# A change to a kernel

A Trainium2 kernel in raw Bass. Each change is traced through the code before it is run; then its result is given, and at the end why.

## The inputs

From the reference program:

~~~python
D_MODEL = 2048
BATCH = 1
SEQ = 512
DEPTH = 1
CTX_LEN = 256
GRID_W = 64
MIX_WIDTH = D_MODEL
A_WIDTH = MIX_WIDTH // 2
A_HEADS = 8
A_HEAD_DIM = A_WIDTH // A_HEADS
A_CHUNK = 128
B_WIDTH = MIX_WIDTH - A_WIDTH
B_HEADS = 8
B_HEAD_DIM = B_WIDTH // B_HEADS
HALF_B = B_HEADS // 2
B_CHUNK = 64
D_FF = 4 * D_MODEL
IN_COLS = 2 * A_WIDTH + 5 * B_WIDTH
EPS = 1e-6
kernel_name = "hybrid_gmlp_hgrn2_dit_layer"
_drawn_inputs = setup_inputs
def setup_inputs(seed: int = 0) -> dict:
    key = jax.random.key(seed)
    ks = jax.random.split(key, 19)
    nrm = jax.random.normal
    d = D_MODEL
    return {
        "x": nrm(ks[0], (BATCH, SEQ, d), jnp.float32),
        "c": nrm(ks[1], (BATCH, d), jnp.float32),
        "ctx": nrm(ks[2], (BATCH, CTX_LEN, d), jnp.float32),
        "c_ctx": nrm(ks[3], (d,), jnp.float32),
        "w_ada": nrm(ks[4], (DEPTH, d, 6 * d), jnp.float32) * d ** -0.5,
        "b_ada": 0.02 * nrm(ks[5], (DEPTH, 6 * d), jnp.float32),
        "norm1_gain": 1.0 + 0.05 * nrm(ks[6], (DEPTH, d), jnp.float32),
        "w_in": nrm(ks[7], (DEPTH, d, IN_COLS), jnp.float32) * d ** -0.5,
        "gmlp_w_s": nrm(ks[8], (DEPTH, A_HEADS, A_CHUNK, A_CHUNK), jnp.float32) * A_CHUNK ** -0.5,
        "gmlp_b_s": 1.0 + 0.05 * nrm(ks[9], (DEPTH, A_HEADS, A_CHUNK), jnp.float32),
        "gmlp_v_gain": 1.0 + 0.05 * nrm(ks[10], (DEPTH, A_HEADS, A_HEAD_DIM), jnp.float32),
        "hgrn_lb_logits": 0.1 * nrm(ks[11], (DEPTH + 1, 2, B_WIDTH), jnp.float32),
        "hgrn_o_gain": 1.0 + 0.05 * nrm(ks[12], (DEPTH, B_HEADS, B_HEAD_DIM), jnp.float32),
        "w_out": nrm(ks[13], (DEPTH, MIX_WIDTH, d), jnp.float32) * MIX_WIDTH ** -0.5,
        "norm2_gain": 1.0 + 0.05 * nrm(ks[14], (DEPTH, d), jnp.float32),
        "w_ff1": nrm(ks[15], (DEPTH, d, D_FF), jnp.float32) * d ** -0.5,
        "w_ff2": nrm(ks[16], (DEPTH, D_FF, d), jnp.float32) * D_FF ** -0.5,
        "final_gain": 1.0 + 0.05 * nrm(ks[17], (d,), jnp.float32),
    }
def setup_inputs(seed=0):
    import zlib
    import numpy as np
    out = dict(_drawn_inputs(seed))
    spreads = {}
    factors = {'ctx': 4.505,
     'c_ctx': 4.182,
     'gmlp_b_s': 3.442,
     'gmlp_v_gain': 3.547,
     'hgrn_lb_logits': 3.096,
     'hgrn_o_gain': 4.019}
    for name, (base, spread) in spreads.items():
        noise = np.random.default_rng([zlib.crc32(name.encode()), seed]).standard_normal(out[name].shape)
        drawn = base * np.exp(spread * noise) if base else spread * noise
        out[name] = __import__('jax').numpy.asarray(drawn.astype(out[name].dtype))
    for name, factor in factors.items():
        out[name] = (out[name] * factor).astype(out[name].dtype)
    return out
~~~

## The kernel

This version passes the check below. Parts that the changes do not touch are left out, as marked.

~~~python
from contextlib import ExitStack
import concourse.bass as bass
from concourse import mybir
F32 = mybir.dt.float32
F32R = mybir.dt.float32r
U8 = mybir.dt.uint8
ACT = mybir.ActivationFunctionType
ALU = mybir.AluOpType
AX = mybir.AxisListType
P = 128
D = 2048
KT = D // P
SEQ, CTX = 512, 256
TT, CT = SEQ // P, CTX // P
HEADS = 8
ROWS, GRID_W = 8, 64
# ... lines 17 to 19 left out
UNIT = 1024
# ... lines 21 to 29 left out
U_OUT = U_GV + 16
U_MLP = U_OUT + 32
# ... lines 32 to 34 left out
def build(nc, ctx_x, x, w_stream, w_ada, cols, small, masks, bs_row, final_row, ws_t, out):
    with ExitStack() as stack:
# ... lines 37 to 47 left out
        w_hi = fixed("w_hi", [P, 2, UNIT], F32R)
        w_lo = fixed("w_lo", [P, 2, UNIT], F32R)
        r1 = where[0]
        h_hi = fixed("h_hi", [P, KT, SEQ], F32R)
        h_lo = fixed("h_lo", [P, KT, SEQ], F32R)
        ada1_w = nc.alloc_sbuf_tensor_at("ada1_w", [P, 4, 4096], F32, offset=r1)
        junk = nc.alloc_sbuf_tensor_at("junk", [P, D], F32, offset=r1)
        ident = fixed("ident", [P, P])
        ones = fixed("ones", [P, 8])
        mask = fixed("mask", [P, LEVELS, P], U8)
        col = fixed("col", [P, 192])
        cs = fixed("cs", [P, KT, 2])
        mod1 = fixed("mod1", [P, 2, KT, 2])
        mod2 = fixed("mod2", [P, 4, KT])
# ... lines 62 to 64 left out
        stat = fixed("stat", [P, 64])
# ... lines 66 to 74 left out
        lbl = fixed("lbl", [P, 2, 2 * HEADS])
# ... lines 76 to 111 left out
        gv = work("gv", 0, [P, 2, TT, 512])
        g1_row = work("g1_row", 48, [P, D])
        g2_row = work("g2_row", 56, [P, D])
        g_tmp = work("g_tmp", 64, [P, 2, 512])
        x_res = work("x_res", 68, [P, TT, D])
# ... lines 117 to 120 left out
        relu_sb = work("relu_sb", 0, [P, 2, SEQ])
        hid_sb = work("hid_sb", 4, [P, 2, SEQ])
        fin_row = work("fin_row", 8, [P, D])
        x_norm = work("x_norm", 16, [P, TT, D])
        hid_hi = work("hid_hi", 16, [P, HT, SEQ], F32R)
        hid_lo = work("hid_lo", 32, [P, HT, SEQ], F32R)
        prep_tmp2 = work("prep_tmp2", 0, [P, 2, SEQ])
        bank = [stack.enter_context(nc.psum_tensor(f"bank{i}", [P, 512], F32)) for i in range(8)]
        def sem(name):
# ... lines 130 to 135 stand in the diff
        ada1_rows, ada1_cols = sem("ada1_rows"), sem("ada1_cols")
# ... lines 137 to 143 stand in the diff
        cgate_read, c_step, c_kd_ready = sem("cgate_read"), sem("c_step"), sem("c_kd_ready")
        c_turned, c_ktok_ready, c_state_done, s_ctx_ready = sem("c_turned"), sem("c_ktok_ready"), sem("c_state_done"), sem("s_ctx_ready")
        vt_made, v_turned = sem("vt_made"), sem("v_turned")
        v_read, proj_read = sem("v_read"), sem("proj_read")
        gate_step, scan_ready = sem("gate_step"), sem("scan_ready")
        scores_done, scores_merged, level_ready, tot_ready = sem("scores_done"), sem("scores_merged"), sem("level_ready"), sem("tot_ready")
        decayed = sem("decayed")
        k_turned, ktok_ready, kv_done, states_ready = sem("k_turned"), sem("ktok_ready"), sem("kv_done"), sem("states_ready")
        o_done, o_root, o_rstd, o_ready, o_turned, head_out = sem("o_done"), sem("o_root"), sem("o_rstd"), sem("o_ready"), sem("o_turned"), sem("head_out")
        ada_landed = [sem(f"ada_landed{i}") for i in range(2)]
        ada_summed, ada_colsum, mod2_made, mod2_step = sem("ada_summed"), sem("ada_colsum"), sem("mod2_made"), sem("mod2_step")
        row_done, row_read = sem("row_done"), sem("row_read")
        u_read, gv_read = sem("u_read"), sem("gv_read")
        gv_step, gv_root, gv_ready, ws_landed = sem("gv_step"), sem("gv_root"), sem("gv_ready"), sem("ws_landed")
        gv_rstd, mixed_head = sem("gv_rstd"), sem("mixed_head")
        mixed_step, mix_a_ready = sem("mixed_step"), sem("mix_a_ready")
# ... lines 160 to 165 stand in the diff
        @block.sync
        def _(sp):
            def load_ada1(i, s, first):
# ... lines 169 to 174 stand in the diff
                    for t in range(CT):
                        sp.dma_start(ctx_tok[:, t], ctx_x[t * P:(t + 1) * P, :]).then_inc(ctx_landed, 16)
            with sp.Fori(1, KT // 4) as i:
                for s in range(4):
                    load_ada1(i, s, False)
            def load_unit(q, r, first=False):
                if not first:
                    sp.wait_ge(lo_done, 4 * (q - 1) + r + 1)
                sp.dma_start(raw[:, r], w_stream[bass.ds(4 * q + r, 1)].rearrange("a p n -> (a p) n")).then_inc(raw_landed[r], 16)
            def load_ada2(n, m, dst=ada_w):
                if not (isinstance(n, int) and n == 0 and m < 2):
                    sp.wait_ge(ada_summed, 16 * n + 2 * m - 2)
                src = w_ada[2 * m * P:(2 * m + 2) * P, bass.ds(4096 + 512 * n, 512)]
                sp.dma_start(dst[:, m % 2], src.rearrange("(t p) c -> p t c", p=P)).then_inc(ada_landed[m % 2], 16)
            for r in range(4):
                load_unit(0, r, True)
            sp.wait_ge(sumsq, CT)
            for t in range(TT):
                sp.dma_start(x_tok[:, t], x[t * P:(t + 1) * P, :]).then_inc(x_landed, 16)
# ... lines 194 to 198 left out
            sp.wait_ge(c_kd_ready, 2 * HEADS)
# ... lines 200 to 211 left out
            sp.wait_ge(mod2_made, 12)
            sp.dma_start(ws[:], ws_t).then_inc(ws_landed, 16)
            sp.dma_start(bs[:], bs_row.partition_broadcast(P)).then_inc(ws_landed, 16)
            for t in range(TT):
                sp.dma_start(x_res[:, t], x[t * P:(t + 1) * P, :]).then_inc(x_res_landed, 16)
# ... lines 217 to 229 left out
            sp.wait_ge(mod2_made, 16)
            sp.dma_start(fin_row[:], final_row.partition_broadcast(P)).then_inc(fin_landed, 16)
# ... lines 232 to 234 left out
            for t in range(TT):
                sp.wait_ge(fin_ready, t + 1)
                sp.dma_start(out[t * P:(t + 1) * P, :], x_res[:, t]).then_inc(stored, 16)
            sp.wait_ge(stored, 16 * TT)
        @block.gpsimd
        def _(pool):
            def lo_unit(q, r):
                pool.wait_ge(hi_done, 4 * q + r + 1)
                pool.tensor_tensor(w_lo[:, r % 2], raw[:, r], w_hi[:, r % 2].bitcast(F32), ALU.subtract).then_inc(lo_done, 1)
# ... lines 244 to 246 left out
            for r in range(2):
                lo_unit(DVE_CUTS // 4, r)
            pool.wait_ge(lo_done, DVE_CUTS + 4 * HEADS)
            for r in (2, 3):
                lo_unit(DVE_CUTS // 4 + HEADS, r)
            with pool.Fori(DVE_CUTS // 4 + HEADS + 1, UNITS // 4) as q:
                for r in range(4):
# ... lines 254 to 263 stand in the diff
            def hi_unit(q, r, static=False):
                if not (static and q == 0 and r < 2):
                    act.wait_ge(unit_used, 4 * q + r - 1)
                act.wait_ge(raw_landed[r], 16 * q + 16)
                act.activation(w_hi[:, r % 2], raw[:, r], ACT.Copy).then_inc(hi_done, 1)
            def hi_next(u0, q, j):
                hi_unit(q + (u0 // 4 + (j + 2) // 4), (j + 2) % 4)
            def roots(n0, count, width, wait_for=True):
                for t in range(count):
                    act.wait_ge(sumsq, n0 + t + 1)
                act.activation(stat[:, n0:n0 + count], stat[:, n0:n0 + count], ACT.Sqrt, bias=stat[:, 63:64], scale=1.0 / width).then_inc(root, 1)
            def prep(n0, count, ntok, hi, s, b):
                for i in range(count):
                    n = n0 + i
                    kt = n % KT
                    act.wait_ge(turned, n + 1)
                    act.activation(hi[:, kt], bank[4 + n % 4][:, 0:ntok], ACT.Identity, bias=b(kt), scale=s(kt)).then_inc(prep_hi, 1)
            act.wait_ge(ones_ready, 2)
            act.wait_ge(ctx_landed, 16 * CT)
            for t in range(CT):
                if t:
                    act.wait_ge(sumsq, t)
                act.activation(x_tok[:, 0], ctx_tok[:, t], ACT.Square, accum_out=stat[:, t:t + 1]).then_inc(sumsq, 1)
# ... lines 287 to 290 left out
            for g in range(4):
                act.activation(ada1_row[0:2, g], bank[g][0:2, :], ACT.Copy).then_inc(ada1_rows, 1)
            act.wait_ge(mod1_step, 2)
            def prep_ctx(n0, count):
                prep(n0, count, CTX, c_hi, lambda k: mod1[:, 1, k, 1:2], lambda k: mod1[:, 0, k, 1:2])
            prep_ctx(0, 6)
            for j in range(16):
                hi_next(U_CTX_V, 0, j)
                if j < 5:
                    prep_ctx(6 + 2 * j, 2)
                if j in (2, 3, 4, 5):
                    t = j - 2
                    act.wait_ge(x_landed, 16 * TT)
                    if t:
                        act.wait_ge(sumsq, CT + t)
                    act.activation(junk[:], x_tok[:, t], ACT.Square, accum_out=stat[:, 2 + t:3 + t]).then_inc(sumsq, 1)
                if j == 5:
                    roots(2, TT, D)
                if j >= 8:
                    prep(KT + 2 * (j - 8), 2, SEQ, h_hi, lambda k: mod1[:, 1, k, 0:1], lambda k: mod1[:, 0, k, 0:1])
                if j % 8 == 7:
# ... lines 312 to 318 stand in the diff
            def c_head_act(h, first):
                for j in range(4):
                    hi_next(U_CTX_HEADS, h, j)
                    if j % 2 == 1:
                        d = j // 2
# ... lines 324 to 329 stand in the diff
            c_head_act(0, True)
            with act.Fori(1, HEADS) as h:
                c_head_act(h, False)
            def v_out(i):
                act.wait_ge(v_turned, i + 1)
                act.activation(v_lat[:, :, (4 + i) * P:(5 + i) * P], bank[(0, 1, 2, 4)[i]][:].rearrange("p (c v) -> p c v", v=P), ACT.Copy).then_inc(v_read, 1)
            for j in range(16):
                hi_next(U_V, 0, j)
                if j == 0:
                    c_ktok_out(HEADS - 1)
                if j == 7:
                    for t in range(TT):
                        act.wait_ge(unit_used, U_V + j + 1)
                        act.activation(v_lat[:, t, 0:512], bank[t][:], ACT.Copy).then_inc(v_read, 1)
                if j > 8 and j % 2 == 1:
# ... lines 345 to 347 left out
                    act.wait_ge(unit_used, U_V + j + 1)
                    act.activation(v_cols[:, i % 2].rearrange("p (c r) -> p c r", r=ROWS), bank[4 + i][:].rearrange("p (r c) -> p c r", c=GRID_W),
                                   ACT.Copy).then_inc(vt_made, 1)
                if j in (12, 14):
                    v_out((j - 12) // 2)
            def scan_act(h, part):
                if part == 0:
                    act.wait_ge(k_turned, h + 1)
                    for d in range(2):
                        act.activation(ktok[:, 3 * d:3 * d + 3], bank[7 - d][:, 0:384].rearrange("p (a b) -> p a b", b=P), ACT.Copy).then_inc(ktok_ready, 1)
                if part == 1:
                    act.wait_ge(o_done, h + 1)
                    for c in range(TT):
                        act.activation(score[:, c], bank[6][:, c * P:(c + 1) * P], ACT.Square, accum_out=stat[:, 16 + c:17 + c]).then_inc(o_root, 1)
                    act.wait_ge(o_root, 5 * h + TT)
                    act.activation(stat[:, 16:20], stat[:, 16:20], ACT.Sqrt, bias=stat[:, 63:64], scale=1.0 / P).then_inc(o_root, 1)
# ... lines 364 to 367 left out
            def head_act(h, u0, scanned, first, scan_of):
                for j in range(8):
# ... lines 370 to 374 left out
                    if j == 1:
                        act.wait_ge(unit_used, 8 * h + (u0 + j + 1))
                        if not first:
                            act.wait_ge(scores_done, 8 * (h - 1) + 1)
                        act.activation(straight(q_sb[:], scanned), permuted(bank[0][:], scanned), ACT.Copy).then_inc(proj_read, 1)
                    if j in (3, 5):
                        d = j // 2 - 1
                        act.wait_ge(unit_used, 8 * h + (u0 + j + 1))
                        act.activation(straight(sig[:, d], scanned), permuted(bank[1 + d][:], scanned), ACT.Sigmoid).then_inc(proj_read, 1)
                    if j == 7:
                        act.wait_ge(unit_used, 8 * h + (u0 + j + 1))
# ... lines 386 to 394 left out
            for j in range(16):
# ... lines 396 to 398 left out
                if j % 2 == 1:
                    act.wait_ge(unit_used, U_GU + j + 1)
                    act.activation(mix[:, j // 2], bank[(j // 2) % 4][:], ACT.Gelu_apprx_tanh).then_inc(u_read, 1)
            def gate_row_out(g, row):
                for c in range(4):
                    act.wait_ge(row_done, 4 * g + c + 1)
                    act.activation(row[:, c * 512:(c + 1) * 512], bank[4 + c][:], ACT.Copy).then_inc(row_read, 1)
            def gv_roots(c):
                act.wait_ge(gv_step, 8 * (c + 1))
                act.activation(stat[:, 20:36], stat[:, 20:36], ACT.Sqrt, bias=stat[:, 63:64], scale=1.0 / P).then_inc(gv_root, 1)
            def gv_out(c, t):
                act.wait_ge(unit_used, U_GV + 8 * c + 8)
                act.activation(gv[:, c, t], bank[4 * c + t][:], ACT.Gelu_apprx_tanh).then_inc(gv_read, 1)
            for j in range(16):
                hi_next(U_GV, 0, j)
                if j == 3:
                    act.wait_ge(head_out, HEADS)
                    gate_row_out(0, g1_row)
                if j == 7:
                    for t in range(TT):
# ... lines 419 to 424 stand in the diff
                    act.wait_ge(mix_a_ready, 4)
                if i == 12:
                    act.wait_ge(mix_a_ready, 8)
                act.activation(h_hi[:, kt], mix[:, kt], ACT.Copy).then_inc(split_hi, 1)
            act.wait_ge(head_out, HEADS)
            act.wait_ge(unit_used, U_OUT)
            for i in range(4):
                split(i)
            for t in range(TT):
                gv_out(1, t)
                if t % 2 == 1:
                    split(3 + t)
                    split(4 + t)
            for j in range(32):
# ... lines 439 to 456 stand in the diff
                act.wait_ge(hid_made, HT * b + t + 1)
                act.activation(hid_hi[:, t], hid_sb[:, t % 2], ACT.Copy).then_inc(hid_hi_made, 1)
            def mlp_act(b):
                for j in range(32):
# ... lines 461 to 467 stand in the diff
                mlp_act(b)
            for j in range(32):
                if j < 30:
                    hi_next(U_MLP, 8 * (BLOCKS - 1), j)
                if j < 16 and j % 2 == 1:
                    hid_act(BLOCKS - 1, j // 2)
            for t in range(TT):
                act.wait_ge(ff2_added, 16 * (BLOCKS - 1) + 12 + t + 1)
                act.activation(junk[:], x_res[:, t], ACT.Square, accum_out=stat[:, 10 + t:11 + t]).then_inc(sumsq, 1)
                act.wait_ge(sumsq, 10 + t + 1)
                act.activation(stat[:, 10 + t:11 + t], stat[:, 10 + t:11 + t], ACT.Sqrt, bias=stat[:, 63:64], scale=1.0 / D).then_inc(root, 1)
        @block.vector
        def _(dve):
# ... lines 481 to 487 stand in the diff
            for i in range(2):
                dve.tensor_tensor(lbt[:, 1 + i], lbl[:, i], lbt[:, 0], ALU.subtract).then_inc(lb_step, 1)
            dve.wait_ge(lb_exp, 1)
            dve.tensor_tensor(lbt[:, 0], lbt[:, 1], lbt[:, 2], ALU.add).then_inc(lb_ready, 1)
            dve.wait_ge(lb_ready, 2)
            dve.reciprocal(lbt[:, 0], lbt[:, 0]).then_inc(lb_ready, 1)
            dve.wait_ge(lb_ready, 3)
            dve.tensor_tensor(lb[:].rearrange("p a b -> p (a b)"), lbt[:, 2], lbt[:, 0], ALU.mult).then_inc(lb_ready, 1)
            dve.wait_ge(lb_ready, 4)
            dve.tensor_scalar(oml[:], lb[:], -1.0, 1.0, ALU.mult, ALU.add).then_inc(lb_ready, 1)
            def norm_rows(n_root, n0, count, dst, src, n_normed):
                dve.wait_ge(root, n_root)
                dve.reciprocal(stat[:, n0:n0 + count], stat[:, n0:n0 + count]).then_inc(rstd, 1)
                dve.wait_ge(rstd, n_root)
                for t in range(count):
                    dve.tensor_scalar(dst[:, t], src[:, t], stat[:, n0 + t:n0 + t + 1], None, ALU.mult).then_inc(normed, 1)
            def prep(n0, count, ntok, tmp, hi, lo, s, b):
                for i in range(count):
                    n = n0 + i
                    kt = n % KT
                    dve.wait_ge(prep_hi, n + 1)
                    if n >= 2:
                        dve.wait_ge(prep_lo, n - 1)
                    dve.tensor_scalar(tmp[:, n % 2, 0:ntok], bank[4 + n % 4][:, 0:ntok], s(kt), b(kt), ALU.mult, ALU.add).then_inc(prep_h, 1)
                    dve.wait_ge(prep_h, n + 1)
                    dve.tensor_tensor(lo[:, kt], tmp[:, n % 2, 0:ntok], hi[:, kt].bitcast(F32), ALU.subtract).then_inc(prep_lo, 1)
# ... lines 514 to 518 left out
            dve.tensor_tensor(mod1[:].rearrange("p a k c -> p (a k) c"), bank[7][:, 0:64].rearrange("p (a c) -> p a c", c=2),
                              B1_COL.unsqueeze(2).to_broadcast([P, 32, 2]), ALU.add).then_inc(mod1_ready, 1)
            dve.wait_ge(mod1_ready, 1)
            dve.tensor_scalar(mod1[:, 1], mod1[:, 1], 1.0, None, ALU.add).then_inc(mod1_step, 1)
            dve.wait_ge(mod1_step, 1)
            dve.tensor_tensor(mod1[:, 1], mod1[:, 1], N1_COL.unsqueeze(2).to_broadcast([P, KT, 2]), ALU.mult).then_inc(mod1_step, 1)
# ... lines 525 to 528 left out
            dve.wait_ge(prep_lo, 2 * KT)
            def cut(h, i):
                dve.wait_ge(hi_done, 4 * h + (DVE_CUTS + i + 1))
                dve.tensor_tensor(w_lo[:, i % 2], raw[:, (DVE_CUTS + i) % 4], w_hi[:, i % 2].bitcast(F32), ALU.subtract).then_inc(lo_done, 1)
# ... lines 533 to 603 left out
            def meet(L):
                for dst, first, step in ((k_meet, 0, 3), (q_meet, 1, 1)):
                    dims = [[4 * SEQ, P], [2 * L, SEQ // (2 * L)], [step * SEQ + L, 2]] + ([[1, L]] if L > 1 else [])
                    src = bass.AP(kq, first * SEQ, dims)
                    if L == 1:
                        dst = dst[:].rearrange("p (b two) -> p b two", two=2)
                    else:
                        dst = dst[:].rearrange("p (b two l) -> p b two l", two=2, l=L)
# ... lines 612 to 620 left out
            def grow(h, i):
                L = 1 << (i - 1)
# ... lines 623 to 662 left out
            def head_result(h, scanned):
                dve.wait_ge(o_turned, h + 1)
                dve.wait_ge(proj_read, 4 * h + 4)
                dst = mix[:, bass.ds(h + 8, 1)].rearrange("p a t -> p (a t)")
                src, g = bank[7][:], g_sb[:]
                if scanned:
                    dst, g = (a.rearrange("p (r c) -> p c r", c=GRID_W) for a in (dst, g))
                    src = src.rearrange("p (c r) -> p c r", r=ROWS)
# ... lines 671 to 722 left out
            def mixing(c):
                for i in range(4):
# ... lines 725 to 730 left out
                    dve.scalar_tensor_tensor(g_tmp[:, i % 2].rearrange("p (n t) -> p n t", t=P), bank[4 * c + i][:].rearrange("p (n t) -> p n t", t=P),
                                             VG_COL[:, h:h + 1], bs[:, h].unsqueeze(1).to_broadcast([P, TT, P]), ALU.mult, ALU.add).then_inc(mixed_step, 1)
                    dve.wait_ge(mixed_step, h + 1)
                    dve.tensor_tensor(mix[:, h], mix[:, h], g_tmp[:, i % 2], ALU.mult).then_inc(mix_a_ready, 1)
# ... lines 735 to 739 left out
            def split(i):
                kt = (i + 8) % KT
                dve.wait_ge(split_hi, i + 1)
                dve.tensor_tensor(h_lo[:, kt], mix[:, kt], h_hi[:, kt].bitcast(F32), ALU.subtract).then_inc(split_lo, 1)
# ... lines 744 to 755 left out
            dve.wait_ge(x_res_landed, 16 * TT)
            dve.wait_ge(row_read, 4)
            def first_residual(c):
                for t in range(TT):
                    n = 4 * c + t
                    dve.wait_ge(out_done, 3 * c + t + 1) if t < 3 else dve.wait_ge(unit_used, U_OUT + 8 * (c + 1))
                    if n >= 2:
                        dve.wait_ge(x_res_ready, n - 1)
                    dve.tensor_tensor(g_tmp[:, n % 2], bank[4 * (c % 2) + t][:], g1_row[:, c * 512:(c + 1) * 512], ALU.mult).then_inc(out_tmp, 1)
                    dve.wait_ge(out_tmp, n + 1)
                    dve.tensor_tensor(x_res[:, t, c * 512:(c + 1) * 512], x_res[:, t, c * 512:(c + 1) * 512], g_tmp[:, n % 2], ALU.add).then_inc(x_res_ready, 1)
# ... lines 767 to 773 left out
            first_residual(1)
            ada2_late(13, 5, 8)
            ada2_take(13, 7)
            ada2_late(14, 0, 8)
            first_residual(2)
            ada2_take(14, 3)
# ... lines 780 to 788 stand in the diff
                if not (isinstance(b, int) and b == 0 and t < 2):
                    dve.wait_ge(hid_ready, HT * b + t - 1)
                dve.tensor_tensor(hid_sb[:, t % 2], relu_sb[:, t % 2], relu_sb[:, t % 2], ALU.mult).then_inc(hid_made, 1)
                dve.wait_ge(hid_hi_made, HT * b + t + 1)
                dve.tensor_tensor(hid_lo[:, t], hid_sb[:, t % 2], hid_hi[:, t].bitcast(F32), ALU.subtract).then_inc(hid_ready, 1)
            def second_residual(b, c, t):
                n = 4 * c + t
                dve.wait_ge(ff2_done, 12 * b + (3 * c + t + 1)) if t < 3 else dve.wait_ge(unit_used, 32 * b + (U_MLP + 16 + 4 * (c + 1)))
                if not (isinstance(b, int) and b == 0 and n < 2):
                    dve.wait_ge(ff2_added, 16 * b + n - 1)
                dve.tensor_tensor(g_tmp[:, n % 2], bank[4 * (1 - c % 2) + t][:], g2_row[:, c * 512:(c + 1) * 512], ALU.mult).then_inc(ff2_tmp, 1)
                dve.wait_ge(ff2_tmp, 16 * b + n + 1)
                dve.tensor_tensor(x_res[:, t, c * 512:(c + 1) * 512], x_res[:, t, c * 512:(c + 1) * 512], g_tmp[:, n % 2], ALU.add).then_inc(ff2_added, 1)
            def mlp_dve(b):
                for t in range(HT):
                    hid(b, t)
                if isinstance(b, int) and b == 0:
# ... lines 806 to 813 left out
            for t in range(TT):
                dve.wait_ge(root, 4 + t)
                dve.reciprocal(stat[:, 10 + t:11 + t], stat[:, 10 + t:11 + t]).then_inc(rstd, 1)
                dve.wait_ge(rstd, 4 + t)
                dve.scalar_tensor_tensor(x_res[:, t], x_res[:, t], stat[:, 10 + t:11 + t], fin_row[:], ALU.mult, ALU.mult).then_inc(fin_ready, 1)
        @block.tensor
        def _(pe):
            pe.wait_ge(cs_ready, 1)
            for k in range(KT):
                pe.wait_ge(ada1_landed[k % 4], 16 * (k // 4) + 16)
                for g in range(8):
                    mm = pe.matmul(bank[g][0:2, :], cs[:, k], ada1_w[:, k % 4, g * 512:(g + 1) * 512], start=(k == 0), stop=(k == KT - 1))
                mm.then_inc(ada1_used if k < KT - 1 else ada1_done, 1)
            pe.wait_ge(ada1_rows, 8)
            for j in range(32):
                mm = pe.transpose(bank[7][:, 2 * j:2 * j + 2], ada1_row[0:2, j // 4, (j % 4) * P:(j % 4 + 1) * P], ident[0:2, 0:2])
            mm.then_inc(ada1_cols, 1)
            def prep(n0, count, src, ntile, n_normed):
# ... lines 832 to 839 stand in the diff
                        mm = pe.transpose(bank[4 + n % 4][:, t * P:(t + 1) * P], src[:, t, kt * P:(kt + 1) * P], ident[:])
                    mm.then_inc(turned, 1)
            pe.wait_ge(mod1_ready, 1)
            prep(0, 6, ctx_tok, CT, CT)
            def tall(r, half, dst, hi, lo, between=(None, None)):
                for k in range(8):
                    if k % 4 == 0 and between[k // 4] is not None:
                        between[k // 4]()
                    kt = 8 * half + k
                    wh, wl = w_hi[:, r % 2, k * P:(k + 1) * P], w_lo[:, r % 2, k * P:(k + 1) * P]
                    pe.matmul(dst, wh, hi[:, kt], start=(kt == 0), stop=False)
                    pe.matmul(dst, wh, lo[:, kt], start=False, stop=False)
                    mm = pe.matmul(dst, wl, hi[:, kt], start=False, stop=(kt == KT - 1))
                return mm
            def wide(r, kts, first, last, banks, hi, lo, tokens, wait_tile=None):
                mms = []
                for k in range(2):
                    if wait_tile is not None:
                        wait_tile(k)
                    for t, b in enumerate(banks):
                        xh, xl = tokens(hi, kts[k], t), tokens(lo, kts[k], t)
                        wh, wl = w_hi[:, r % 2, k * 512:(k + 1) * 512], w_lo[:, r % 2, k * 512:(k + 1) * 512]
# ... lines 862 to 869 left out
            for j in range(16):
                pe.wait_ge(lo_done, U_CTX_V + j + 1)
                c, i = j // 8, j % 8
                if c == 0:
                    pe.wait_ge(prep_lo, 2 * i + 2)
                mm, _ = wide(j % 4, (2 * i, 2 * i + 1), i == 0, i == 7, bank[2 * c:2 * c + 2], c_hi, c_lo, raster)
                mm.then_inc(unit_used, 1)
# ... lines 877 to 880 left out
            def c_turn(h):
                pe.wait_ge(c_kd_ready, 2 * h + 2)
                for d in range(2):
                    for t in range(CT):
                        mm = pe.transpose(bank[6][:, (2 * d + t) * P:(2 * d + t + 1) * P], c_kd[:, d, t * P:(t + 1) * P], ident[:])
                mm.then_inc(c_turned, 1)
            def c_states(h):
                pe.wait_ge(c_ktok_ready, h + 1)
                for d in range(2):
                    for t in range(CT):
                        mm = pe.matmul(bank[7][:, d * P:(d + 1) * P], c_ktok[:, 2 * d + t], v_ctx[:, t, bass.ds(P * h, P)], start=(t == 0), stop=(t == CT - 1))
                mm.then_inc(c_state_done, 1)
            def c_head_pe(h, first):
                for j in range(4):
                    pe.wait_ge(lo_done, 4 * h + (U_CTX_HEADS + j + 1))
                    d = j // 2
                    if j % 2 == 0 and not first:
                        pe.wait_ge(cgate_read, 2 * h - 1 + d)
                    if j == 2 and not first:
                        c_turn(h - 1)
# ... lines 901 to 908 stand in the diff
            def ada2_colsum(n, b=7, acc=ada_acc):
                pe.wait_ge(ada_summed, 16 * n + 16)
                for i in range(4):
                    mm = pe.matmul(bank[b][:, 508 + i:509 + i], acc[:, i * P:(i + 1) * P], ones[:, 0:1], start=True, stop=True)
                mm.then_inc(ada_colsum, 1)
            V_BANK = (0, 1, 2, 4)
            def v_turn_pe(i):
                pe.wait_ge(vt_made, i + 1)
                pe.wait_ge(v_read, 4)
                for c in range(TT):
                    mm = pe.transpose(bank[V_BANK[i]][:, c * P:(c + 1) * P], v_cols[:, i % 2, c * P:(c + 1) * P], ident[:])
                mm.then_inc(v_turned, 1)
            for j in range(16):
                pe.wait_ge(lo_done, U_V + j + 1)
# ... lines 923 to 931 left out
                mm.then_inc(unit_used, 1)
# ... lines 933 to 1031 left out
            def gate_row(g):
                for c in range(4):
                    for i in range(4):
                        k = 4 * c + i
                        src = mod2[:, 3 * g, k:k + 1].to_broadcast([P, P])
# ... lines 1037 to 1045 left out
            for j in range(16):
                pe.wait_ge(lo_done, U_GV + j + 1)
# ... lines 1048 to 1053 left out
                mm.then_inc(unit_used, 1)
# ... lines 1055 to 1062 left out
            for j in range(32):
                pe.wait_ge(lo_done, U_OUT + j + 1)
                c, i = j // 8, j % 8
                if i == 0:
                    if c == 0:
                        pe.wait_ge(mixed_step, 4)
                    elif c == 1:
# ... lines 1070 to 1076 left out
                order = [(2 * i + k + 8) % KT for k in range(2)]
                tile_ready = (lambda k, i=i: pe.wait_ge(split_lo, 2 * i + k + 1)) if c == 0 else None
                mm, mms = wide(j % 4, order, i == 0, i == 7, bank[4 * (c % 2):4 * (c % 2) + 4], h_hi, h_lo, raster, tile_ready)
                for m in mms[:-1]:
                    m.then_inc(out_done, 1)
                mm.then_inc(unit_used, 1)
                if j in (12, 18, 25, 30):
                    n = 10 + j // 6
                    pe.wait_ge(out_tmp, 4 * (n - 11) if n < 15 else 12)
                    if n == 15:
# ... lines 1087 to 1095 stand in the diff
                        if t < 4:
                            if not first:
# ... lines 1098 to 1114 stand in the diff
                for j in range(16):
                    pe.wait_ge(lo_done, 32 * b + (U_MLP + 16 + j + 1))
                    c, i = j // 4, j % 4
                    banks = bank[4:8] if c % 2 == 0 else bank[0:4]
                    if i == 0:
                        if c == 0:
                            if first:
# ... lines 1122 to 1124 left out
                        elif c == 1:
# ... lines 1126 to 1132 left out
                    mm.then_inc(unit_used, 1)
# ... lines 1134 to 1136 left out
def tall_units(w):
    n = w.shape[1] // P
    return w.reshape(2, 8, P, n, P).transpose(3, 0, 2, 1, 4).reshape(2 * n, P, UNIT)
def wide_units(w):
    k, n = w.shape[0] // (2 * P), w.shape[1] // 512
    return w.reshape(k, 2, P, n, 512).transpose(3, 0, 2, 1, 4).reshape(n * k, P, UNIT)
def kernel(**inputs):
# ... lines 1144 to 1147 left out
    w_in, w_out, w1, w2 = a["w_in"][0], a["w_out"][0], a["w_ff1"][0], a["w_ff2"][0]
    U, V, Q, I, FF, FB, G = (w_in[:, 1024 * i:1024 * (i + 1)] for i in range(7))
    def tile(w, h):
        return w[:, h * P:(h + 1) * P]
    parts = [wide_units(I)]
    for h in range(HEADS):
        parts += [tall_units(tile(FF, h)), tall_units(tile(FB, h))]
    parts += [wide_units(I[:, :512]), tall_units(I[:, 512:])]
    for h in range(HEADS):
        parts += [tall_units(tile(w, h)) for w in (Q, FF, FB, G)]
# ... lines 1158 to 1164 stand in the diff
        return v.reshape(-1, P).T
    b_ada = a["b_ada"][0]
    cond = np.stack([columns(a["c"][0]), columns(a["c_ctx"])], 2).reshape(P, 2 * KT)
    cols = np.concatenate([cond, columns(b_ada), columns(a["norm1_gain"][0]), columns(a["norm2_gain"][0]),
                           a["gmlp_v_gain"][0].T, a["hgrn_o_gain"][0].T, np.zeros((P, 16), np.float32)], 1)
    small = a["hgrn_lb_logits"].reshape(2, 2, HEADS, P).transpose(3, 0, 1, 2).reshape(P, 4 * HEADS)
    t = np.arange(P)
    mask = np.stack([((t[:, None] >> i) == (t[None, :] >> i) ^ 1) for i in range(LEVELS)], 1).astype(np.float32)
    arrays = {
        "ctx_x": a["ctx"][0], "x": a["x"][0], "w_stream": stream, "w_ada": a["w_ada"][0], "cols": cols, "small": small,
        "ident": np.eye(P, dtype=np.float32), "mask": mask, "bs_row": a["gmlp_b_s"][0], "final_row": a["final_gain"],
# ... lines 1176 to 1180 left out
    out = nc.dram_tensor("out", (SEQ, D), F32, kind="ExternalOutput").ap()
# ... lines 1182 to 1184 left out
~~~

## The check

Each version is built for the chip and then run in the instruction-level simulator with its race detector on. The run must end, and the outputs must be finite and agree with the reference within bounds. A version can fail by a data race, a semaphore race, a deadlock, NaN or inf, wrong values, a read of memory that it has not written, or a refusal by the build. The simulator fills memory that was never written with NaN and refuses most reads of bytes that still belong to an earlier tile. The race detector takes semaphore waits and drains, with what follows from them, as order. Queue order serves between TensorE's matmuls and transposes, except in the row-tile case below; on another engine it does not order a compute instruction's write after an earlier compute instruction's read, whatever the distance. It also counts as data races, when nothing orders them, two engines on one PSUM bank and 32-partition quadrant, reads included; two matmuls from different row tiles of one tiling mode into one bank and quadrant; and two Pool instructions in which different Q7 cores both read or both write the same 16 partitions, the cores being counted from each operand's start partition. A wait on an engine's compute instruction covers its earlier compute instructions. Most reads of SBUF or PSUM bytes last written under another tensor's name are refused, padding included.

## Change 1, to the kernel above

~~~diff
--- before.py
+++ after.py
@@ -130,6 +130,7 @@
             return stack.enter_context(nc.semaphore(name))
         raw_landed = [sem(f"raw_landed{i}") for i in range(4)]
         hi_done, lo_done, unit_used = sem("hi_done"), sem("lo_done"), sem("unit_used")
+        cols_landed = sem("cols_landed")
         small_landed, ctx_landed, x_landed = sem("small_landed"), sem("ctx_landed"), sem("x_landed")
         ada1_landed = [sem(f"ada1_landed{i}") for i in range(4)]
         ada1_used, ada1_done = sem("ada1_used"), sem("ada1_done")
@@ -137,7 +138,7 @@
         cs_ready, ones_ready, mod1_ready, mod1_step = sem("cs_ready"), sem("ones_ready"), sem("mod1_ready"), sem("mod1_step")
         lb_step, lb_exp, lb_ready = sem("lb_step"), sem("lb_exp"), sem("lb_ready")
         mask_ready = sem("mask_ready")
-        sumsq, root, rstd, normed = sem("sumsq"), sem("root"), sem("rstd"), sem("normed")
+        sumsq, root, rstd, normed, normed_act = sem("sumsq"), sem("root"), sem("rstd"), sem("normed"), sem("normed_act")
         turned, prep_hi, prep_h, prep_lo = sem("turned"), sem("prep_hi"), sem("prep_h"), sem("prep_lo")
         cv_read = sem("cv_read")
         c_scan = sem("c_scan")
@@ -160,6 +161,7 @@
         split_hi, split_lo, x_res_landed = sem("split_hi"), sem("split_lo"), sem("x_res_landed")
         out_done, out_tmp, x_res_ready = sem("out_done"), sem("out_tmp"), sem("x_res_ready")
         relu_made, hid_made, hid_hi_made, hid_ready = sem("relu_made"), sem("hid_made"), sem("hid_hi_made"), sem("hid_ready")
+        part_squared, total_squared = sem("part_squared"), sem("total_squared")
         ff2_done, ff2_tmp, ff2_added = sem("ff2_done"), sem("ff2_tmp"), sem("ff2_added")
         fin_landed, fin_ready, stored = sem("fin_landed"), sem("fin_ready"), sem("stored")
         block = stack.enter_context(nc.Block())
@@ -169,6 +171,7 @@
                 if not first:
                     sp.wait_ge(ada1_used, 4 * (i - 1) + s + 1)
                 sp.dma_start(ada1_w[:, s], w_ada[bass.ds((4 * i + s) * P, P), 0:4096]).then_inc(ada1_landed[s], 16)
+            sp.dma_start(col[:], cols).then_inc(cols_landed, 16)
             for s in range(4):
                 load_ada1(0, s, True)
                 if s == 1:
@@ -254,10 +257,10 @@
                     lo_unit(q, r)
         @block.scalar
         def _(act):
-            for dst, src in ((col[:], cols), (lbl[:].rearrange("p a b -> p (a b)"), small), (ident[:], masks[0]), ):
+            for dst, src in ((lbl[:].rearrange("p a b -> p (a b)"), small), (ident[:], masks[0])):
                 act.dma_start(dst, src).then_inc(small_landed, 16)
             act.dma_start(mask_f32[:], masks[1]).then_inc(small_landed, 16)
-            act.wait_ge(small_landed, 64)
+            act.wait_ge(cols_landed, 16)
             act.activation(cs[:], C_COL, ACT.Silu).then_inc(cs_ready, 1)
             act.wait_ge(lb_step, 2)
             act.activation(lbt[:, 1:3], lbt[:, 1:3], ACT.Exp).then_inc(lb_exp, 1)
@@ -312,7 +315,6 @@
                     for t in range(CT):
                         act.wait_ge(unit_used, U_CTX_V + j + 1)
                         act.activation(v_ctx[:, t, (j // 8) * 512:(j // 8 + 1) * 512], bank[2 * (j // 8) + t][:], ACT.Copy).then_inc(cv_read, 1)
-            act.wait_ge(prep_lo, 2 * KT)
             def c_ktok_out(h):
                 act.wait_ge(c_turned, h + 1)
                 act.activation(c_ktok[:], bank[6][:].rearrange("p (a b) -> p a b", b=P), ACT.Copy).then_inc(c_ktok_ready, 1)
@@ -324,6 +326,8 @@
                         act.wait_ge(unit_used, 4 * h + (U_CTX_HEADS + j + 1))
                         if not first:
                             act.wait_ge(c_step, 4 * h)
+                        elif d == 0:
+                            act.wait_ge(prep_lo, 2 * KT)
                         act.activation(c_sig[:, d], bank[d][:, 0:CTX], ACT.Sigmoid).then_inc(cgate_read, 1)
                     if j == 2 and not first:
                         c_ktok_out(h - 1)
@@ -419,6 +423,13 @@
                         gv_out(0, t)
                 if j == 9:
                     gv_roots(0)
+            def row_squares(c):
+                for t in range(TT):
+                    act.wait_ge(x_res_ready, 4 * c + t + 1)
+                    if c == 0 and t == 0:
+                        act.wait_ge(split_lo, 16)
+                    act.activation(x_norm[:, t, c * 512:(c + 1) * 512], x_res[:, t, c * 512:(c + 1) * 512], ACT.Square,
+                                   accum_out=stat[:, 36 + 4 * t + c:37 + 4 * t + c]).then_inc(part_squared, 1)
             def split(i):
                 kt = (i + 8) % KT
                 if i == 8:
@@ -439,18 +450,29 @@
                 if j == 0:
                     gv_roots(1)
                 hi_next(U_OUT, 0, j)
+                if j in (12, 20, 28):
+                    row_squares(j // 8 - 1)
                 if j in (1, 4):
                     for i in range(4):
                         split(8 + 4 * (j // 4) + i)
-            for t in range(TT):
-                act.wait_ge(x_res_ready, 12 + t + 1)
-                act.activation(x_norm[:, t], x_res[:, t], ACT.Square, accum_out=stat[:, 6 + t:7 + t]).then_inc(sumsq, 1)
-            roots(6, TT, D)
+            row_squares(3)
+            act.wait_ge(total_squared, 1)
+            act.activation(stat[:, 6:10], stat[:, 6:10], ACT.Sqrt, bias=stat[:, 63:64], scale=1.0 / D).then_inc(root, 1)
+            act.wait_ge(rstd, 3)
+            def norm_res(c):
+                for t in (2, 3):
+                    act.activation(x_norm[:, t, c * 512:(c + 1) * 512], x_res[:, t, c * 512:(c + 1) * 512], ACT.Copy,
+                                   scale=stat[:, 6 + t:7 + t]).then_inc(normed_act, 1)
+            norm_res(0)
             act.wait_ge(mod2_step, 2)
-            prep(2 * KT, KT, SEQ, h_hi, lambda k: mod2[:, 2, k:k + 1], lambda k: mod2[:, 1, k:k + 1])
+            for c in range(4):
+                if c < 3:
+                    norm_res(c + 1)
+                prep(2 * KT + 4 * c, 4, SEQ, h_hi, lambda k: mod2[:, 2, k:k + 1], lambda k: mod2[:, 1, k:k + 1])
             act.wait_ge(prep_lo, 3 * KT)
             def hid_act(b, t):
-                act.wait_ge(unit_used, 32 * b + (U_MLP + 2 * t + 2))
+                first = isinstance(b, int) and b == 0 and t == 0
+                act.wait_ge(unit_used, 32 * b + (U_MLP + (3 if first else 2 * t + 2)))
                 if not (isinstance(b, int) and b == 0 and t < 2):
                     act.wait_ge(hid_made, HT * b + t - 1)
                 act.activation(relu_sb[:, t % 2], bank[t % 4][:], ACT.Relu).then_inc(relu_made, 1)
@@ -461,7 +483,10 @@
                     hi_next(U_MLP, 8 * b, j)
                     if isinstance(b, int) and b == 0 and j == 8:
                         gate_row_out(1, g2_row)
-                    if j < 16 and j % 2 == 1:
+                    if isinstance(b, int) and b == 0 and j in (1, 2, 3):
+                        if j > 1:
+                            hid_act(b, j - 2)
+                    elif j < 16 and j % 2 == 1:
                         hid_act(b, j // 2)
             mlp_act(0)
             with act.Fori(1, BLOCKS - 1) as b:
@@ -481,7 +506,8 @@
             dve.memset(ones[:], 1.0).then_inc(ones_ready, 1)
             dve.memset(stat[:, 63:64], EPS).then_inc(ones_ready, 1)
             dve.memset(c_decay[:], 1.0).then_inc(ones_ready, 1)
-            dve.wait_ge(small_landed, 64)
+            dve.wait_ge(cols_landed, 16)
+            dve.wait_ge(small_landed, 48)
             dve.tensor_copy(mask[:], mask_f32[:]).then_inc(mask_ready, 1)
             dve.tensor_tensor(lbt[:, 0], lbl[:, 0], lbl[:, 1], ALU.max).then_inc(lb_ready, 1)
             dve.wait_ge(lb_ready, 1)
@@ -780,9 +806,21 @@
             ada2_late(15, 0, 8)
             ada2_take(15, 3)
             first_residual(3)
-            norm_rows(3, 6, TT, x_norm, x_res, 6)
+            dve.wait_ge(part_squared, 16)
+            dve.tensor_reduce(stat[:, 6:10], stat[:, 36:52].rearrange("p (t c) -> p t c", c=4), AX.X, ALU.add).then_inc(total_squared, 1)
+            dve.wait_ge(root, 3)
+            dve.reciprocal(stat[:, 6:10], stat[:, 6:10]).then_inc(rstd, 1)
+            dve.wait_ge(rstd, 3)
+            def norm_res(c):
+                for t in (0, 1):
+                    dve.tensor_scalar(x_norm[:, t, c * 512:(c + 1) * 512], x_res[:, t, c * 512:(c + 1) * 512], stat[:, 6 + t:7 + t], None,
+                                      ALU.mult).then_inc(normed, 1)
+            norm_res(0)
             dve.wait_ge(mod2_step, 2)
-            prep(2 * KT, KT, SEQ, prep_tmp2, h_hi, h_lo, lambda k: mod2[:, 2, k:k + 1], lambda k: mod2[:, 1, k:k + 1])
+            for c in range(4):
+                if c < 3:
+                    norm_res(c + 1)
+                prep(2 * KT + 4 * c, 4, SEQ, prep_tmp2, h_hi, h_lo, lambda k: mod2[:, 2, k:k + 1], lambda k: mod2[:, 1, k:k + 1])
             dve.wait_ge(prep_lo, 3 * KT)
             def hid(b, t):
                 dve.wait_ge(relu_made, HT * b + t + 1)
@@ -832,8 +870,12 @@
                 for i in range(count):
                     n = n0 + i
                     kt = n % KT
-                    if n % KT == 0:
-                        pe.wait_ge(normed, n_normed)
+                    if n < 2 * KT:
+                        if kt == 0:
+                            pe.wait_ge(normed, n_normed)
+                    elif kt % 4 == 0:
+                        pe.wait_ge(normed, n_normed + 2 * (kt // 4) + 2)
+                        pe.wait_ge(normed_act, 2 * (kt // 4) + 2)
                     if n >= 4:
                         pe.wait_ge(prep_h, n - 3)
                     for t in range(ntile):
@@ -901,8 +943,7 @@
                     tall(j, j % 2, bank[d][:, 0:CTX], c_hi, c_lo).then_inc(unit_used, 1)
                 if not first:
                     c_states(h - 1)
-            pe.wait_ge(cv_read, 4)
-            pe.wait_ge(prep_lo, 2 * KT)
+            pe.wait_ge(cv_read, 2)
             c_head_pe(0, True)
             with pe.Fori(1, HEADS) as h:
                 c_head_pe(h, False)
@@ -1087,9 +1128,28 @@
                         pe.wait_ge(mod2_made, 15)
                     ada2_colsum(n, 7 if n == 13 else 3, ada_acc2)
             pe.wait_ge(out_tmp, 16)
-            prep(2 * KT, KT, x_norm, TT, CT + 2 * TT)
+            prep(2 * KT, 5, x_norm, TT, CT + TT)
+            def first_units():
+                for half in range(2):
+                    for k in range(8):
+                        kt = 8 * half + k
+                        for t in range(2):
+                            if k == 0:
+                                pe.wait_ge(lo_done, U_MLP + 2 * half + t + 1)
+                            if t == 0:
+                                pe.wait_ge(prep_lo, 2 * KT + kt + 1)
+                            wh, wl = w_hi[:, t, k * P:(k + 1) * P], w_lo[:, t, k * P:(k + 1) * P]
+                            pe.matmul(bank[t][:], wh, h_hi[:, kt], start=(kt == 0), stop=False)
+                            pe.matmul(bank[t][:], wh, h_lo[:, kt], start=False, stop=False)
+                            mm = pe.matmul(bank[t][:], wl, h_hi[:, kt], start=False, stop=(kt == KT - 1))
+                            if k == 7:
+                                mm.then_inc(unit_used, 1)
+                        if kt < KT - 5:
+                            prep(2 * KT + kt + 5, 1, x_norm, TT, CT + TT)
             def mlp_pe(b, first):
-                for j in range(16):
+                if first:
+                    first_units()
+                for j in range(4 if first else 0, 16):
                     pe.wait_ge(lo_done, 32 * b + (U_MLP + j + 1))
                     t = j // 2
                     if j % 2 == 0:
@@ -1098,17 +1158,7 @@
                                 pe.wait_ge(ff2_tmp, 16 * (b - 1) + 12 + t + 1)
                         else:
                             pe.wait_ge(relu_made, HT * b + t - 3)
-                    if first and j < 2:
-                        for k in range(8):
-                            kt = 8 * j + k
-                            pe.wait_ge(prep_lo, 2 * KT + kt + 1)
-                            wh, wl = w_hi[:, j % 2, k * P:(k + 1) * P], w_lo[:, j % 2, k * P:(k + 1) * P]
-                            pe.matmul(bank[0][:], wh, h_hi[:, kt], start=(kt == 0), stop=False)
-                            pe.matmul(bank[0][:], wh, h_lo[:, kt], start=False, stop=False)
-                            mm = pe.matmul(bank[0][:], wl, h_hi[:, kt], start=False, stop=(kt == KT - 1))
-                    else:
-                        mm = tall(j % 4, j % 2, bank[t % 4][:], h_hi, h_lo)
-                    mm.then_inc(unit_used, 1)
+                    tall(j % 4, j % 2, bank[t % 4][:], h_hi, h_lo).then_inc(unit_used, 1)
                     if first and j == 5:
                         pe.wait_ge(mod2_made, 16)
                         gate_row(1)
@@ -1158,7 +1208,10 @@
     parts += [tall_units(U), wide_units(V), wide_units(np.concatenate([w_out[1024:], w_out[:1024]], 0))]
     for b in range(BLOCKS):
         s = slice(1024 * b, 1024 * (b + 1))
-        parts += [tall_units(w1[:, s]), wide_units(w2[s])]
+        first = tall_units(w1[:, s])
+        if b == 0:
+            first[[1, 2]] = first[[2, 1]]
+        parts += [first, wide_units(w2[s])]
     stream = np.concatenate(parts, 0)
     assert stream.shape[0] == UNITS
     def columns(v):
~~~

### Trace

1. Hunks in order.
 - Semaphores `cols_landed`, `normed_act`, `part_squared`, `total_squared` are added.
 - The `col` load moves to the SP queue. ScalarE waits `cols_landed` 16; VectorE also waits `small_landed` 48.
 - ScalarE's `prep_lo` 2*KT wait moves into `c_head_act(0)`.
 - `row_squares(c)` puts partial squares in `stat` 36..51 and scratch in `x_norm`, at j = 12, 20, 28 and after the loop.
 - `roots(6, TT, D)` becomes a VectorE reduce plus a ScalarE Sqrt. `norm_res` splits normalisation: VectorE tokens 0, 1; ScalarE tokens 2, 3.
 - ScalarE and VectorE prep run in four chunks of four.
 - `hid_act` timing changes for block 0.
 - TensorE prep waits per chunk; `cv_read` drops from 4 to 2 and a `prep_lo` wait goes.
 - TensorE prepares five tiles, then `first_units()` interleaves four MLP units, banks 0 and 1, with the remaining prep.
 - Stream units 1 and 2 of MLP block 0 swap.

2. Does `ident` land before TensorE reads it? ScalarE no longer waits for it. `small_landed` now has three DMAs, lbl, ident and mask, so 48 is the full count; the Trainium skill's DMA page says only the full count means all data landed. TensorE's first transpose follows `pe.wait_ge(ada1_rows, 8)`, of which the printed ScalarE loop gives four. The other four stand in left-out lines, presumably on VectorE, behind its 48 wait. `col` itself is covered by `cols_landed` on both printed readers. No failure shows here.

3. Does the context stage lose an order? TensorE's first head writes banks 0 and 1. `cv_read` 2 comes from the j = 7 copies of exactly those banks; j = 15 copies read banks 2 and 3. `c_hi`/`c_lo` were waited for up to `prep_lo` 16 by the c == 0 units. `c_turn` at h = 1 writes bank 6 after `c_kd_ready`, which VectorE raises after its retained `dve.wait_ge(prep_lo, 2 * KT)`. `v_ctx` for `c_states` is covered by `c_ktok_ready`, later on ScalarE than all four copies. ScalarE's first `c_sig` write stays behind the moved wait. The relaxation holds.

4. Can `row_squares` stall the U_OUT loop? At j = 12, c = 0, `x_res_ready` 1..4 needs `first_residual(0)`, fed by units 0..7; ScalarE has already made hi of unit 14. At j = 20, hi of unit 22 needed unit 20 used, which TensorE reaches only past its j = 18 `out_tmp` 8 wait. At j = 28, hi of unit 30 needed unit 28 used, past the j = 25 `out_tmp` 12 wait. These trips do not form a cycle. The early write into `x_norm` (offsets 16 to 48 KiB) has a `split_lo` 16 wait before it, matching the reads of `mix`; the placement of `mix` is left out.

5. Are the statistics ordered? Sixteen partials raise `part_squared` to 16; VectorE reduces columns 36..51 to 6..9, raises `total_squared`; ScalarE takes roots, raising `root` to 3; VectorE inverts, raising `rstd` to 3; both wait. `normed` goes 6, 8, 10, 12, 14 and `normed_act` 2, 4, 6, 8, matching `n_normed + 2 * (kt // 4) + 2` with n_normed = 6. Counts agree.

6. The stream swap: tall units are 2t + half, so swapping 1 and 2 gives (t0,h0), (t1,h0), (t0,h1), (t1,h1). `first_units` waits `U_MLP + 2 * half + t + 1` and uses slot t, the unit's parity. Weights match.

7. Can `first_units` proceed to half 1? Hi units on ScalarE: `hi_next(U_OUT, 0, j)` makes unit U_OUT + j + 2; the last, j = 31, gives q = U_OUT/4 + 8, r = 1, unit U_MLP + 1. The next is `hi_next(U_MLP, 0, 0)` in `mlp_act(0)`, unit U_MLP + 2. Before it in program order come the chunked prep over all 16 tiles and `act.wait_ge(prep_lo, 3 * KT)`, that is 48.
 TensorE: `prep(2 * KT, 5, ...)` turns kt 0..4. Then in half 0, after kt = 0 it turns 5, after kt = 3 it turns 8, after kt = 7 it turns 12. Thirteen tiles are turned, so `turned` stands at 32 + 13 = 45.
 Half 1 begins with kt = 8, k = 0, t = 0: `pe.wait_ge(lo_done, U_MLP + 2 * half + t + 1)` is U_MLP + 3, needing the low half of unit U_MLP + 2. The Pool's `lo_unit` for it waits `hi_done` U_MLP + 3, which only `hi_next(U_MLP, 0, 0)` supplies.

8. Can ScalarE reach that `hi_next`? Its last prep chunk, c = 3, covers n = 44..47. n = 44 passes with `turned` 45. n = 45 does `act.wait_ge(turned, 46)`. That increment comes from `prep(2 * KT + kt + 5, 1, ...)` after kt = 8, behind TensorE's blocked `lo_done` wait. The cycle is therefore: TensorE waits for the Pool's low half, the Pool for ScalarE's `hi_done`, ScalarE for TensorE's `turned` 46. VectorE also stops, at `prep_hi` 46. SP can load raw data but cannot break this, and no printed line makes hi of unit U_MLP + 2 elsewhere: the diff prints the whole ScalarE section between U_OUT and `mlp_act(0)`.
 Could the old order have escaped? It turned all 16 tiles before the first MLP unit, and ran j = 0 and 1 only on units U_MLP and U_MLP + 1, so its prep needed nothing from unit U_MLP + 2. The cycle is new.

9. A second place, the tail: `roots(6, TT, D)` used to close `sumsq` at 10 (context 2, x 4, residual 4). The residual squares now raise `part_squared`. The final loop still has `act.wait_ge(sumsq, 10 + t + 1)`: its first square brings `sumsq` to 7, while it asks for 11 on the same engine. That wait would never be met on the printed increments.

10. Weighing: steps 2 to 6 give no printed race or wrong layout before the MLP; the early `x_norm` scratch depends on left-out placement and remains a small risk. Step 7 and 8 form a cycle that every schedule reaches before block 0 completes two output tiles, and step 9 would stop the run again later. The forecast is a hang at the first MLP units, with TensorE at `lo_done` U_MLP + 3 and ScalarE at `turned` 46.

Verdict before the run: it deadlocks (chance of passing: 2 in 100).

### Result

The version deadlocked.

~~~text
DeadlockException: Deadlock detected!
simulate(): machine quiescent with 9 timeline(s) still parked — deadlock:
  Core 0: PE waits for PL, PL waits for ACT, ACT waits for PE.
  The program has branches, so an instruction said to be still to come may never run.
  Core 0: PE is stuck at I-8360 (EventSemaphore, just before kernel.py:1142): lo_done (Sem105) is 194 and must be >= 195. PL I-937 (TensorTensor, kernel.py:246) adds 1 on each pass of its loop, and PL is stuck in that loop at I-945; 3 more instructions would add to it.
  Core 0: PL is stuck at I-945 (TensorTensor, kernel.py:246): hi_done (Sem104) is 194 and must be >= 195. ACT I-1904 (Activation, kernel.py:271) would add 1, but comes 4 instructions after I-1896, where ACT is stuck; 93 more instructions would add to it.
  Core 0: ACT is stuck at I-1896 (Activation, kernel.py:283): turned (Sem132) is 45 and must be >= 46. PE I-8372 (Matmult, kernel.py:882) would add 1, but comes 10 instructions after I-8360, where PE is stuck; 2 more instructions would add to it.
  Core 0: DVE is stuck at I-4214 (EventSemaphore, just before kernel.py:537): prep_hi (Sem133) is 45 and must be >= 46. ACT I-1896 (Activation, kernel.py:283) would add 1, but ACT is stuck at it; 2 more instructions would add to it.
  Core 0: SP is stuck at I-10180 (FusedRegOps, just before k
~~~

## Trying a fix

Steps 7 and 8: PE holds at `lo_done` 194 of 195, PL at `hi_done` 194 of 195, ACT at `turned` 45 of 46. ACT must cast units `U_MLP + 2` and `U_MLP + 3` before n = 45, once each. Step 9's `sumsq` wait needs 6 as its base.

~~~diff
--- before.py
+++ after.py
@@ -469,4 +469,7 @@
                 if c < 3:
                     norm_res(c + 1)
+                if c == 3:
+                    for j in range(2):
+                        hi_next(U_MLP, 0, j)
                 prep(2 * KT + 4 * c, 4, SEQ, h_hi, lambda k: mod2[:, 2, k:k + 1], lambda k: mod2[:, 1, k:k + 1])
             act.wait_ge(prep_lo, 3 * KT)
@@ -481,5 +484,6 @@
             def mlp_act(b):
                 for j in range(32):
-                    hi_next(U_MLP, 8 * b, j)
+                    if not (isinstance(b, int) and b == 0 and j < 2):
+                        hi_next(U_MLP, 8 * b, j)
                     if isinstance(b, int) and b == 0 and j == 8:
                         gate_row_out(1, g2_row)
@@ -500,5 +504,5 @@
                 act.wait_ge(ff2_added, 16 * (BLOCKS - 1) + 12 + t + 1)
                 act.activation(junk[:], x_res[:, t], ACT.Square, accum_out=stat[:, 10 + t:11 + t]).then_inc(sumsq, 1)
-                act.wait_ge(sumsq, 10 + t + 1)
+                act.wait_ge(sumsq, 6 + t + 1)
                 act.activation(stat[:, 10 + t:11 + t], stat[:, 10 + t:11 + t], ACT.Sqrt, bias=stat[:, 63:64], scale=1.0 / D).then_inc(root, 1)
         @block.vector
~~~

The two casts wait for `unit_used` 193 and 194. PE raises both after kt = 7, which needs only `prep_lo` 40, already fed by earlier chunks; PE then finds both low halves before turning n = 45. Skipping j = 0 and 1 keeps each unit cast once. The tail asks for `sumsq` 7 to 10, which its squares supply. The main remaining risk is a race or overlap around the early `x_norm` scratch, whose neighbours are partly left out. Chance of passing: 85 in 100.

The patched version passed the check.

The run confirms that the ring is gone and that the tail's `sumsq` base of 6 is met; neither of the two repairs was tested alone, and the patched version was not run on a chip. The patch cures both faults and gives up no part of the change. "ACT must cast units" before n = 45 is too strong: by the code, TensorE turning tiles 13 to 15 before half 1's wait should also do, not run.

## Why change 1 failed

The deciding rule is in the code: each engine's program stops at an unmet wait, so a wait must not stand ahead of work that its producer needs first. In the first kernel `prep(2 * KT, KT, ...)` turned all 16 tiles before any MLP unit, and `roots(6, TT, D)` followed four squares that raised `sumsq` to 10 before the tail. A chip would hang too; the Trainium skill's hang page lists unsatisfiable semaphore waits as a usual cause.

The trace in hindsight. The forecast was right, and steps 7 and 8 decided it. Step 2 rested on left-out lines and a guess, "presumably on VectorE", for the other four `ada1_rows`; step 4 on the unprinted placement of `mix`. The patched version leaves those places alone and passes, so the check finds no fault at either; where the left-out lines stand remains unprinted. Step 9's second hang is real by the code, though the first run stopped before it.

To carry over. When a consumer loop is interleaved with the preparation that feeds it, follow each new or moved wait back through its producers, and check whether any of them stands, on its own engine, behind work that needs a step which this wait holds back. When increments move to a new semaphore, recount every later wait on the old one.
